# A change to a kernel

A Trainium2 kernel in raw Bass. Each change is traced through the code before it is run; then its result is given, and at the end why.

## The inputs

From the reference program:

~~~python
D_MODEL = 1024
BATCH = 1
SEQ = 512
DEPTH = 1
GLA_HEADS = 4
GLA_DK = 128
GLA_DV = 256
GLA_KW = GLA_HEADS * GLA_DK
GLA_VW = GLA_HEADS * GLA_DV
GATE_RANK = 16
GATE_NORMALIZER = 16.0
GLA_CHUNK = 64
CONV_WIDTH = 1024
CONV_GROUPS = 8
CONV_K = 3
PLE_DIM = 256
EPS = 1e-6
SPLITS = [GLA_KW, GLA_KW, GLA_VW, GLA_VW, GATE_RANK,
          CONV_WIDTH, CONV_WIDTH, CONV_WIDTH, CONV_WIDTH,
          D_MODEL, D_MODEL]
IN_COLS = sum(SPLITS)
MLSTM_HEADS = 4
MLSTM_DH = 128
MLSTM_W = MLSTM_HEADS * MLSTM_DH
MLSTM_CHUNK = 128
CONV_W = 5
N_MGATES = 4 * MLSTM_HEADS
DIFF_HEADS = 4
DIFF_DH = 64
DIFF_DV = 2 * DIFF_DH
DIFF_QK_W = DIFF_HEADS * 2 * DIFF_DH
DIFF_W = DIFF_HEADS * DIFF_DV
Q_BLOCK = 128
OFF_MQ = 0
OFF_MK = OFF_MQ + MLSTM_W
OFF_MV = OFF_MK + MLSTM_W
OFF_MO = OFF_MV + MLSTM_W
OFF_MG = OFF_MO + MLSTM_W
OFF_DQ = OFF_MG + N_MGATES
OFF_DK = OFF_DQ + DIFF_QK_W
OFF_DV = OFF_DK + DIFF_QK_W
OFF_GATE = OFF_DV + DIFF_W
N_BRANCH = 2
N_EXPERTS = 16
def setup_inputs(seed=0):
    out = dict(first_inputs(seed))
    for name, value in second_inputs(seed + 1).items():
        if name != "x":
            out[name + "_2"] = value
    return out
def setup_inputs(seed=0):
    import zlib
    import numpy as np
    out = dict(_drawn_inputs(seed))
    spreads = {}
    factors = {'b_merge': 8.0,
     'b_gk': 8.0,
     'gla_norm_g': 2.814,
     'norm_ple_g': 4.002,
     'norm_mix_g_2': 4.399,
     'conv_b_2': 63.433,
     'mlstm_norm_g_2': 24.998,
     'diff_norm_g_2': 8.0,
     'norm_ffn_g_2': 5.709,
     'norm_f_g_2': 31.003}
    for name, (base, spread) in spreads.items():
        noise = np.random.default_rng([zlib.crc32(name.encode()), seed]).standard_normal(out[name].shape)
        drawn = base * np.exp(spread * noise) if base else spread * noise
        out[name] = __import__('jax').numpy.asarray(drawn.astype(out[name].dtype))
    for name, factor in factors.items():
        out[name] = (out[name] * factor).astype(out[name].dtype)
    return out
~~~

## The kernel

This version passes the check below. Parts that the changes do not touch are left out, as marked.

~~~python
import math
from contextlib import ExitStack
import concourse.bass as bass
from concourse import mybir
F32 = mybir.dt.float32
F32R = mybir.dt.float32r
I32 = mybir.dt.int32
ALU = mybir.AluOpType
ACT = mybir.ActivationFunctionType
AX = mybir.AxisListType.X
P = 128
S = 512
TT = S // P
D = 1024
# ... lines 15 to 27 left out
NH, DDH, DDV = 4, 64, 128
LAM_INIT = 0.8 - 0.6 * math.exp(-0.3 * 0)
NE, CAP, FF = 16, 64, 2048
# ... lines 31 to 76 left out
        self.name, self.i, self.nk, self.bank, self.k0 = name, i, nk, bank, k0
# ... lines 78 to 92 left out
    def columns(name, i, w, off, bank=None):
# ... lines 94 to 100 left out
    def halves(name, w, banks=(None,)):
# ... lines 102 to 172 left out
    when, at = [], -1
# ... lines 174 to 180 left out
        at = max(at, -1 if n < SLOTS else want, free)
# ... lines 182 to 200 left out
class Steps:
    def __init__(self, sem, names, rounds=1):
        self.base = 0
        if isinstance(sem, Steps):
            self.base, sem = sem.base + sem.rounds * len(sem.names), sem.sem
        self.sem, self.names, self.rounds, self.next = sem, list(names), rounds, 0
        self.index = {n: k for k, n in enumerate(self.names)}
        assert len(self.index) == len(self.names)
    def done(self, instruction, name):
        assert self.next < len(self.names) * self.rounds, name
        want = self.names[self.next % len(self.names)]
        assert want == name, (name, want)
        self.next += 1
        instruction.then_inc(self.sem, 1)
    def count(self, name, i=0):
        return self.base + i * len(self.names) + (self.index[name] + 1)
def kernel_program(nc, xT_in, pT_in, table, tri_in, gla_mask_in, rstm_in, negm_in, m01_in, dist_in, tiles_in,
                   wgk_in, gkw_in, mgw_in, selg_in, diff_lam_2, w_router_2, experts_in, norm_f_g_2, x3_store, rows_store, out):
    ctx = ExitStack()
    with ctx:
        base = (nc.sbuf_base + 31) // 32 * 32
        def at(name, shape, kb, dt=F32):
            n = 4
            for d in shape[1:]:
                n *= d
            kb += 16 if kb >= 192 else 0
            assert base + kb * KB + n <= nc.sbuf_usable_end, (name, kb, n)
            return nc.alloc_sbuf_tensor_at(name, shape, dt, offset=base + int(kb * KB))
        def sem(name):
            return ctx.enter_context(nc.semaphore(name))
# ... lines 231 to 294 left out
        dgf = at("dgf", [P, TT, P], 200.5)
        rf = at("rf", [P, S], 202.5)
# ... lines 297 to 338 left out
        ring_a = at("ring_a", [P, RING_A + LATE, FF], 80)
        ring_b = at("ring_b", [P, RING_B, FF], 0)
        x2 = at("x2", [P, TT, D], 64)
# ... lines 342 to 348 stand in the diff
        selm = at("selm", [P, 32], 206.125)
        lg = at("lg", [P, TT, NE], 206.25)
        aff = at("aff", [P, TT, NE], 206.5)
        pos = at("pos", [P, TT, NE], 206.75)
        esm = at("esm", [P, 64], 207)
# ... lines 354 to 371 left out
        picks = at("picks", [P, TT, CAP], 205.5)
        pickg = at("pickg", [P, TT, 2, CAP], 197.5)
        hid = at("hid", [P, 2, S], 201.5)
# ... lines 375 to 380 stand in the diff
        ident = at("ident", [P, P], 192)
        ones = at("ones", [P, P], 192.5)
        vec = at("vec", [P, NVEC], 193)
        eps = at("eps", [P, 1], 193.625)
        warm = at("warm", [P, 1], 193.6875)
        gf2 = at("gf2", [P, KD], 193.75)
        sm = at("sm", [P, 64], 194)
        dsm = at("dsm", [P, 64], 194.25)
# ... lines 389 to 394 stand in the diff
        def glog(i):
            return glog_b[:, i, :] if i < 2 else glog_a[:, (0, 4, 5, 1, 2, 3)[i - 2], :]
# ... lines 397 to 409 left out
        set_pool = Steps(sem("constants"), ["eps", "ones", "reset1", "reset"])
        set_act = Steps(sem("setup_act"), ["warm", "root"])
        set_dve = Steps(sem("setup_dve"), ["gf2", "gks", "mgs"])
        u_act = Steps(sem("mix_act"), [f"hi{k}" for k in range(KD)] + [f"sq{k}" for k in range(KD)] + ["root"])
        u_dve = Steps(sem("mix_dve"), [f"lo{k}" for k in range(KD)] + [f"sum{k}" for k in range(5, KD)] + ["sum", "R"])
        u_pool = Steps(sem("mix_pool"), [f"sum{k}" for k in range(1, 4)])
        u_pe = Steps(sem("mix_pe"), ["sum"])
# ... lines 417 to 421 left out
        gk_dve = Steps(sem("gate_dve"), [f"min{h}" for h in range(GH)]
                       + [f"{a}{h}" for h in range(GH) for a in ("sum", "scan")])
# ... lines 424 to 431 left out
        ss_act = Steps(sem("gla_squares"), [f"ss{h}" for h in range(GH)] + ["root"], 4)
        rs_dve = Steps(sem("gla_rstd"), ["rstd"], 4)
# ... lines 434 to 445 left out
        o1_pool = Steps(u_pool, [f"sum{k}" for k in range(1, KD)])
        p_act = Steps(sem("p_act"), ["hi0", "hi1"])
        p_dve = Steps(sem("p_dve"), ["lo0", "lo1"])
        r_one = Steps(sem("ple_sum"), ["sum", "R"])
        pr_act = Steps(sem("ple_root"), ["root"])
        pr_dve = Steps(sem("ple_rstd"), ["rstd", "dg", "R"])
# ... lines 452 to 454 left out
        f_one = Steps(sem("final_sum"), ["sum", "gates", "R"])
        fn_act = Steps(pr_act, ["root"])
        fn_dve = Steps(pr_dve, ["ma", "mb", "v", "rstd", "dg", "R", "gates"])
# ... lines 458 to 470 left out
        r_dve = Steps(gk_dve, ["f", "lf", "bf", "bb", "c", "mf", "mb", "g0", "g1", "l0", "l1", "am",
                                        "mo0", "mo1", "mi", "mi0", "mi1", "s0", "s1", "gm", "mt", "a1", "a2",
                                        "a3", "spd"])
        r_act = Steps(gk_act, ["bias", "abs", "exp", "ln", "sp", "nm", "e1", "e2", "e3", "cols0", "cols1", "spb"])
# ... lines 475 to 492 left out
        f_ag = Steps(o1_dve, [f"ag{m}" for m in range(MH * TT)] + ["rstd"])
        f_act = Steps(dc_act, ["root", "sig"])
# ... lines 495 to 505 left out
        d_a = Steps(l_cs, ["rec", "rl", "p", "a"], 16)
# ... lines 507 to 509 left out
        d_q = Steps(ss_act, ["q0", "q1", "q2", "q3", "root"], 4)
        d_r = Steps(l_arg, ["rstd"], 4)
# ... lines 512 to 520 left out
        s_rw = sem("router_in")
        s_tri = sem("triangle_in")
        s_g = sem("gain_in")
# ... lines 524 to 530 stand in the diff
        s_ring = [sem(f"ring_in{s}") for s in range(RING + EXTRA + 1)]
        s_used = sem("ring_used")
        x_pe = Steps(sem("gather_pe"), ["gather", "xgTa", "xgT"], 16)
        x_act = Steps(sem("gather_act"), ["xga", "xg"], 16)
        x_dve = Steps(sem("gather_dve"), [f"picks{t}" for t in range(TT)] + ["pick", "xea", "xe"], 16)
# ... lines 536 to 548 stand in the diff
            return dsm[:, c:c + width]
        def state_chunks(d):
            return list(range(TT)) if d == 0 else list(range(TT))[::-1]
        def mrow(h, d):
            return 32 * d + h
        def turn(name, i, first, count):
            k = SLOT.get((name, i), -1) - first
            return k if SLOT.get((name, i)) is not None and 0 <= k < count else None
# ... lines 557 to 592 left out
        def _(sp):
# ... lines 594 to 598 left out
            def load_weights(first, last):
                for m in range(first, last):
                    g, n = MOVES[m]
                    if g == ONCE:
                        sp.wait_ge(t_pe.sem, t_pe.count("thrT"))
# ... lines 604 to 649 left out
                load_weights(RING_A + row + 3, RING_A + row + 4)
            sp.wait_ge(t_pe.sem, t_pe.count("x3"))
# ... lines 652 to 658 stand in the diff
                sp.dma_start(out[0, t * P:(t + 1) * P, :], fin[:, t, :]).then_inc(s_store[t % 2], 16)
            for t in range(2):
                sp.wait_ge(s_store[t], 32)
        @block.gpsimd
        def _(pool):
            set_pool.done(pool.memset(eps[:, :], EPS), "eps")
# ... lines 665 to 668 left out
            for k in range(1, 4):
                pool.wait_ge(u_act.sem, u_act.count(f"sq{k}"))
                if k > 1:
                    pool.wait_ge(u_pool.sem, u_pool.count(f"sum{k - 1}"))
                a = xsq[:, 0, :] if k == 1 else xacc[:, :]
                u_pool.done(pool.tensor_tensor(xacc[:, :], a, xsq[:, k, :], ALU.add), f"sum{k}")
            for k in range(1, KD):
                pool.wait_ge(o1_act.sem, o1_act.count(f"sq{k}"))
                if k > 1:
                    pool.wait_ge(o1_pool.sem, o1_pool.count(f"sum{k - 1}"))
                a = psq[:, 0, :] if k == 1 else pacc[:, :]
                o1_pool.done(pool.tensor_tensor(pacc[:, :], a, psq[:, k % 2, :], ALU.add), f"sum{k}")
# ... lines 681 to 707 left out
            t_pool.done(pool.memset(rwg[:, :, :], 0.0), "zero")
# ... lines 709 to 715 left out
            t_pool.done(pool.iota(iot[:, :], pattern=[[1, CAP]], base=1, channel_multiplier=0,
                                  allow_small_or_imprecise_dtypes=True), "iota")
# ... lines 718 to 724 stand in the diff
                            f"y{t}")
        @block.scalar
        def _(act):
            act.dma_start(vec[:, :], table[:, P:P + NVEC]).then_inc(s_vec, 16)
            act.dma_start(ident[:, :], table[:, 0:P]).then_inc(s_table, 16)
            act.wait_ge(set_pool.sem, set_pool.count("eps"))
            set_act.done(act.activation(warm[:, :], eps[:, :], ACT.Copy), "warm")
# ... lines 732 to 739 left out
            def evict(gr):
# ... lines 741 to 755 left out
                elif name in ("ga", "gc"):
# ... lines 757 to 759 left out
                    read1(gr, scr[c][:, 0:S], ACT.Sigmoid, bias=vcol("merge", 8 * c + i))
# ... lines 761 to 763 left out
                elif name == "out":
                    read_done(act, "out", i)
                    o1_act.done(act.activation(g_hi[:, i, :], x1[:, i, :], ACT.Copy, scale=vcol("ple", i)), f"hi{i}")
                    if i >= 3:
                        act.wait_ge(o1_pool.sem, o1_pool.count(f"sum{i - 2}"))
# ... lines 769 to 806 left out
            def convolved(n):
                act.wait_ge(mq_dve.sem, mq_dve.count("c4", n))
                mq_act.done(act.activation(mqkT[:, n, :], scr[1 + n % 2][:, 0:S], ACT.Silu, bias=vcol("cb2", n)), "silu")
# ... lines 810 to 852 left out
            def normed(i):
                act.wait_ge(rs_dve.sem, rs_dve.count("rstd", i))
# ... lines 855 to 875 left out
            def gate_rows():
                act.wait_ge(r_dve.sem, r_dve.count("s1"))
# ... lines 878 to 933 left out
            def biases(h):
# ... lines 935 to 939 left out
                d_al.done(act.activation(alih[:, :], alibi[:, :], ACT.Copy,
                                         scale=-(2.0 ** (-8 * (h + 1) / NH)) * DDH ** 0.5), "al")
            def attention(k):
# ... lines 943 to 954 left out
                if k >= 4 and (k - 4) % TT == TT - 1:
                    h = (k - 4) // TT
                    act.wait_ge(d_r.sem, d_r.count("rstd", h))
                    for c in range(TT):
                        d_od.done(act.activation(od[:, c, :], ps[:, 5 + h % 2, c * P:(c + 1) * P], ACT.Copy,
                                                 scale=dsm[:, 48 + c:49 + c]), f"o{c}")
# ... lines 961 to 973 left out
            def route_square(k):
                if k == 0:
                    act.wait_ge(do_lo.sem, do_lo.count("lo", NH - 1))
                elif k == 4:
                    act.wait_ge(t_pe.sem, t_pe.count("partA"))
                read_done(act, "out2", k)
                t_act.done(act.activation(rsq[:, k % 4, :], xT[:, k, :], ACT.Square), f"sq{k}")
            def chain(name, i):
# ... lines 982 to 991 left out
                elif (name, i) in GLA:
                    for what, n in GLA[name, i]:
# ... lines 994 to 997 left out
                        elif what == "D":
                            gated(n)
                elif (name, i) == ("proj", 4):
                    act.wait_ge(r_one.sem, r_one.count("sum"))
                    pr_act.done(act.activation(sm[:, 48:52], ps[:, 7, 0:TT], ACT.Sqrt, bias=eps[:, :], scale=1.0 / D), "root")
                elif (name, i) == ("dq", 0):
                    act.wait_ge(fn_dve.sem, fn_dve.count("v"))
                    fn_act.done(act.activation(sm[:, 48:56], sm[:, 48:56], ACT.Sqrt), "root")
# ... lines 1006 to 1052 left out
            for k in range(KD):
                act.wait_ge(s_xk[k // 2], 16)
                u_act.done(act.activation(u_hi[:, k, :], x_in[:, k, :], ACT.Copy, scale=vcol("mix", k)), f"hi{k}")
# ... lines 1056 to 1062 left out
            act.wait_ge(u_pe.sem, u_pe.count("sum"))
            act.wait_ge(set_pool.sem, set_pool.count("eps"))
            u_act.done(act.activation(R[:, :], ps[:, 7, :], ACT.Sqrt, bias=eps[:, :], scale=1.0 / D), "root")
            for gr in STREAM:
# ... lines 1067 to 1079 left out
                    k = gr.i
                    act.wait_ge(s_p, 16)
                    p_act.done(act.activation(pT_hi[:, k, :], pT_raw[:, k, :], ACT.Copy), f"hi{k}")
# ... lines 1083 to 1090 stand in the diff
            for t, b in enumerate((0, 4, 6, 0)):
                act.wait_ge(t_pe.sem, t_pe.count(f"x{t}"))
                t_act.done(act.activation(x2[:, t, :].rearrange("p (d c) -> p d c", d=2), ps[:, b:b + 2, :], ACT.Copy), f"x{t}")
            act.wait_ge(s_tri, 16)
            t_act.done(act.activation(tri_r[:, :], tri_raw[:, :], ACT.Copy), "tri")
            t_act.done(act.activation(ones_r[:, :], ones[:, :], ACT.Copy), "ones")
# ... lines 1097 to 1101 left out
            for e in range(NE - 1):
                used(act, e, 7)
                for q in range(2):
                    e_act.done(act.activation(hid[:, q, :], ps[:, q, :], ACT.Silu), f"s{q}")
                gathered(e + 1)
                act.wait_ge(e_pe.sem, e_pe.count("hT", e))
                e_act.done(act.activation(hidT[:, 0, :, :], ps[:, 6, :], ACT.Copy), "hT0")
                act.wait_ge(e_pe.sem, e_pe.count("place", e))
                e_act.done(act.activation(place[:, :], ps[:, 5, :], ACT.Copy), "place")
                used(act, e, 23)
                e_act.done(act.activation(ye[:, :], ps[:, 4, :], ACT.Copy), "ye")
            used(act, NE - 1, 7)
            for q in range(2):
                last_act.done(act.activation(hid[:, q, :], ps[:, q, :], ACT.Silu), f"s{q}")
            act.dma_start(gbc[:, :], norm_f_g_2.partition_broadcast(P)).then_inc(s_g, 16)
# ... lines 1117 to 1129 stand in the diff
                        z_act.done(act.activation(zsq[:, t, :], acc[:, t, 0:S], ACT.Square, accum_out=esm[:, 16 + t:17 + t]),
                                   f"l{t}")
            act.wait_ge(z_dve.sem, z_dve.count("bias"))
            for t, b in enumerate((6, 7, 0, 1)):
                if t != 2:
                    act.wait_ge(last_pe.sem, last_pe.count(f"r{t}"))
                    half = ps[:, b, :]
                else:
                    act.wait_ge(z_dve.sem, z_dve.count(f"all{t}"))
                    half = acc[:, t, S:D]
                z_act.done(act.activation(zsq[:, TT + t, :], half, ACT.Square, accum_out=esm[:, 24 + t:25 + t]), f"r{t}")
# ... lines 1141 to 1147 stand in the diff
        def _(dve):
            def split1(n):
                dve.wait_ge(t_hi, n + 1)
# ... lines 1151 to 1156 left out
            def low(out, value, high):
                return dve.tensor_tensor(out, value, high.bitcast(F32), ALU.subtract)
            def evict(gr):
# ... lines 1160 to 1189 left out
                elif name == "zc":
# ... lines 1191 to 1197 left out
                    cv_dve.done(low(yc_lo[:, i, :], y[:, 0:S], yc_hi[:, i, :]), "lo")
                    dve.wait_ge(cv_dve.sem, cv_dve.count("lo", i))
                elif name in ("ya", "yc"):
# ... lines 1201 to 1204 left out
                    if c:
# ... lines 1206 to 1209 left out
                        me_dve.done(low(e_lo[:, i, :], scr[3][:, 0:S], e_hi[:, i, :]), "lo")
# ... lines 1211 to 1220 left out
                elif name == "gate":
                    if i == 0:
                        dve.wait_ge(pr_act.sem, pr_act.count("root"))
                        link(pr_dve, dve.reciprocal(sm[:, 52:56], sm[:, 48:52]), "rstd")
# ... lines 1225 to 1280 left out
                elif name == "out2":
# ... lines 1282 to 1285 left out
                    if i == KD - 1:
                        dve.wait_ge(t_pe.sem, t_pe.count("partB"))
                        t_dve.done(dve.tensor_copy(lpart[:, :], ps[:, 2, :]), "part")
# ... lines 1289 to 1297 left out
            def log_gates():
# ... lines 1299 to 1302 left out
                for h in range(GH):
# ... lines 1304 to 1306 left out
                    dve.wait_ge(gk_dve.sem, gk_dve.count(f"sum{h}"))
# ... lines 1308 to 1340 left out
                a_dve.done(dve.copy_predicated(scoresT[:, :, :], gla_mask[:, :, :], tiles4(ps[:, 6, :])), "at")
# ... lines 1342 to 1351 left out
            def root(i):
                dve.wait_ge(ss_act.sem, ss_act.count("root", i))
# ... lines 1354 to 1369 left out
            def link(steps, ins, name):
                steps.done(ins, name)
                dve.wait_ge(steps.sem, steps.count(name))
# ... lines 1373 to 1377 left out
            def gate_forget():
                dve.wait_ge(r_act.sem, r_act.count("bias"))
# ... lines 1380 to 1406 left out
                link(r_dve, dve.tensor_tensor(sp_, g_, mi, ALU.add), "s0")
                link(r_dve, dve.tensor_tensor(sp_, sp_, mo, ALU.subtract), "s1")
# ... lines 1409 to 1422 left out
            def final_norm():
                dve.wait_ge(f_one.sem, f_one.count("sum"))
# ... lines 1425 to 1429 left out
                dve.wait_ge(fn_act.sem, fn_act.count("root"))
# ... lines 1431 to 1517 left out
            def mlstm_scale():
                dve.wait_ge(f_act.sem, f_act.count("root"))
# ... lines 1520 to 1545 left out
            def attention(k):
                if k >= 4 and (k - 4) % TT == TT - 1:
                    h = (k - 4) // TT
                    dve.wait_ge(d_q.sem, d_q.count("root", h))
                    d_r.done(dve.reciprocal(dsm[:, 48:52], dsm[:, 44:48]), "rstd")
                if k < ND:
# ... lines 1552 to 1557 left out
                    bias = alih[:, (TT - 1 - q) * P:(TT - 1 - q) * P + S]
# ... lines 1559 to 1563 left out
                if 0 <= k - 1 < ND:
# ... lines 1565 to 1567 left out
                    dve.wait_ge(d_a.sem, d_a.count("rec", n))
# ... lines 1569 to 1583 left out
            def chain(name, i):
# ... lines 1585 to 1633 left out
                elif (name, i) == ("ub", 3):
                    dve.wait_ge(t_pe.sem, t_pe.count("rf"))
                    link(t_dve, dve.tensor_copy(rf[:, :], ps[:, 2, :]), "rf")
# ... lines 1637 to 1653 left out
            def part(k):
# ... lines 1655 to 1673 left out
            for k in range(5, KD):
                dve.wait_ge(u_act.sem, u_act.count(f"sq{k}"))
                if k > 5:
                    dve.wait_ge(u_dve.sem, u_dve.count(f"sum{k - 1}"))
                u_dve.done(dve.tensor_tensor(xsq[:, 4, :], xsq[:, 4, :], xsq[:, k, :], ALU.add), f"sum{k}")
            for n in pre[3:]:
                if n == pre[4]:
                    dve.wait_ge(u_pool.sem, u_pool.count("sum3"))
                    dve.wait_ge(u_dve.sem, u_dve.count(f"sum{KD - 1}"))
                    u_dve.done(dve.tensor_tensor(xacc[:, :], xacc[:, :], xsq[:, 4, :], ALU.add), "sum")
                split1(n)
            dve.wait_ge(s_table, 16)
            dve.wait_ge(u_pe.sem, u_pe.count("sum"))
            dve.wait_ge(u_act.sem, u_act.count("root"))
            u_dve.done(dve.reciprocal(R[:, :], R[:, :]), "R")
            dve.wait_ge(u_dve.sem, u_dve.count("R"))
            for gr in STREAM:
# ... lines 1691 to 1703 left out
                if gr.name in ("q", "k"):
                    k = gr.g
                    part(k)
                    dve.wait_ge(h_act.sem, h_act.count(f"hi{k}"))
                    h_dve.done(low(n_lo[:, k, :], scr[2 + k % 2][:, 0:S], n_hi[:, k, :]), f"lo{k}")
# ... lines 1709 to 1711 left out
                if gr.name == "out" and gr.i < 2:
                    k = gr.i
                    dve.wait_ge(p_act.sem, p_act.count(f"hi{k}"))
                    p_dve.done(low(pT_lo[:, k, :], pT_raw[:, k, :], pT_hi[:, k, :]), f"lo{k}")
                if not early:
                    splits(gr)
                if (gr.name, gr.i) == ("gate", KD - 1):
                    gate_low(KD - 1)
# ... lines 1720 to 1727 stand in the diff
            link(t_dve, dve.reciprocal(esm[:, 8:12], esm[:, 4:8]), "rstd")
            link(t_dve, mul(lg[:, :, :], lg[:, :, :], per_token(8)), "lg")
            dve.wait_ge(t_act.sem, t_act.count("exp"))
            link(t_dve, dve.tensor_reduce(esm[:, 24:28], lg[:, :, :], AX, ALU.add), "sum")
            link(t_dve, dve.reciprocal(esm[:, 28:32], esm[:, 24:28]), "rec")
            dve.wait_ge(t_pool.sem, t_pool.count("inf"))
            t_dve.done(mul(affp[:, :, :, 0:NE].rearrange("p n h e -> p h n e"), lg[:, :, :].rearrange("p (h n) e -> p h n e", n=2),
                           esm[:, 28:32].rearrange("p (h n) -> p h n", n=2).unsqueeze(3).to_broadcast([P, 2, 2, NE])), "aff")
            t_dve.done(mul(aff[:, :, :], lg[:, :, :], per_token(28)), "affk")
            dve.wait_ge(t_pe.sem, t_pe.count("affT"))
            for n in range(CAP // 8):
                values = aw[:, :] if n else ps[0:64, 2, 0:S // 2]
                eight = top[:, 1 + 8 * n:9 + 8 * n]
                link(t_dve, dve.max(eight, values), f"top{n}")
                if n + 1 < CAP // 8:
                    link(t_dve, dve.match_replace(aw[:, :], eight, values, -1.0), f"rep{n}")
            link(t_dve, dve.tensor_copy(topb[:, :], top[32:64, :]), "topb")
            link(t_dve, dve.tensor_tensor(least[:, :], top[0:NE, :], topb[0:NE, ::-1], ALU.min), "least")
            link(t_dve, dve.tensor_reduce(thr[:, :], least[:, :], AX, ALU.max), "thr")
            dve.wait_ge(t_pe.sem, t_pe.count("thrT"))
            limit = ps[:, 3, 0:NE].unsqueeze(1).to_broadcast([P, TT, NE])
            t_dve.done(dve.tensor_tensor(chosen[:, 0, :, :], aff[:, :, :], limit, ALU.is_gt), "gt")
            t_dve.done(dve.tensor_tensor(chosen[:, 1, :, :], aff[:, :, :], limit, ALU.is_equal), "eq")
            dve.wait_ge(t_dve.sem, t_dve.count("gt"))
            t_dve.done(dve.tensor_reduce(gsum[:, :], chosen[:, 0, :, :].bitcast(F32).rearrange("p t e -> p e t"), AX, ALU.add), "gsum")
            dve.wait_ge(t_pe.sem, t_pe.count("count"))
            link(t_dve, mul(counted[:, :, :, :], chosen[:, :, :, :].bitcast(F32), ps[:, 2, 0:2 * TT * NE].rearrange(
                "p (a t e) -> p a t e", a=2, e=NE)), "counted")
            link(t_dve, dve.tensor_tensor(pos[:, :, :], counted[:, 0, :, :], counted[:, 1, :, :], ALU.add), "pos")
            dve.wait_ge(t_pool.sem, t_pool.count("iota"))
            gain = vec[:, col["ffn"]:col["ffn"] + KD].rearrange("p (h c) -> p c h", h=2).unsqueeze(3).to_broadcast([P, 4, 2, CAP])
            def choose(e):
                at = pos[:, :, e:e + 1].to_broadcast([P, TT, CAP])
                number = iot[:, :].unsqueeze(1).to_broadcast([P, TT, CAP])
                for t in range(TT):
                    x_dve.done(dve.tensor_scalar(picks[:, t, :], iot[:, :], pos[:, t, e:e + 1], esm[:, 8 + t:9 + t],
# ... lines 1764 to 1779 left out
            for e in range(NE):
                if e:
                    placed(e - 1)
                    dve.wait_ge(e_pe.sem, e_pe.count("place", e - 1))
                else:
                    used(dve, 0, ONCE)
                weight = aff[:, :, e:e + 1].to_broadcast([P, TT, CAP])
# ... lines 1787 to 1790 left out
                    dve.wait_ge(e_dve.sem, e_dve.count("pg1", e))
                    choose(e + 1)
                if e + 1 < NE:
# ... lines 1794 to 1800 stand in the diff
                    e_dve.done(mul(hid[:, q, :], hid[:, q, :], ps[:, 2 + q, :]), f"hid{q}")
                if e + 1 < NE:
                    dve.wait_ge(e_pe.sem, e_pe.count("hT", e))
                else:
                    dve.wait_ge(last_pe.sem, last_pe.count("hT1"))
# ... lines 1806 to 1811 stand in the diff
            dve.wait_ge(s_g, 16)
            for t in range(TT):
                dve.wait_ge(z_dve.sem, z_dve.count(f"sum{t}"))
                z_dve.done(mul(fin[:, t, 0:S], acc[:, t, 0:S], gbc[:, 0:S]), f"g{t}")
            dve.wait_ge(z_act.sem, z_act.count(f"l{TT - 1}"))
            z_dve.done(dve.tensor_scalar(esm[:, 28:32], esm[:, 16:20], 1 / D, EPS, ALU.mult, ALU.add), "bias")
            for t, b in enumerate((6, 7, 0, 1)):
                if t == 1:
                    dve.wait_ge(last_pe.sem, last_pe.count("r2"))
                    z_dve.done(dve.tensor_tensor(acc[:, 2, S:D], acc[:, 2, S:D], ps[:, 0, :], ALU.add), "all2")
                dve.wait_ge(z_act.sem, z_act.count(f"root{t}"))
                link(z_dve, dve.reciprocal(esm[:, 32 + t:33 + t], esm[:, 20 + t:21 + t]), f"rstd{t}")
                half = acc[:, t, S:D] if t == 2 else ps[:, b, :]
                z_dve.done(dve.scalar_tensor_tensor(out=fin[:, t, S:D], in0=half, scalar=esm[:, 32 + t:33 + t],
                                                    in1=gbc[:, S:D], op0=ALU.mult, op1=ALU.mult), f"y{t}")
        @block.tensor
        def _(pe):
            def group1(gr):
# ... lines 1830 to 1835 left out
                if (name, i) == ("k", 3):
                    pe.wait_ge(u_act.sem, u_act.count("root"))
# ... lines 1838 to 1869 left out
                if name in ("gk", "mg"):
# ... lines 1871 to 1876 left out
                    for k in range(KD):
# ... lines 1878 to 1880 left out
                        mm = pe.matmul(ps[c:c + 32, gr.bank, :], w[:, k, :], x[:, k, :], start=k < 4, stop=k >= 4,
                                       skip_group_check=True)
# ... lines 1883 to 1954 left out
                    pe.wait_ge(a_dve.sem, a_dve.count("at", i - 1))
# ... lines 1956 to 1965 left out
                pe.wait_ge(a_dve.sem, a_dve.count("at", i))
# ... lines 1967 to 1989 left out
                    pe.wait_ge(a_dve.sem, a_dve.count("at", i + 1))
# ... lines 1991 to 2105 left out
            def chain(name, i):
                if (name, i) == ("q", 2):
                    pe.wait_ge(u_dve.sem, u_dve.count("sum"))
# ... lines 2109 to 2121 left out
                elif (name, i) == ("proj", 4):
                    pe.wait_ge(o1_pool.sem, o1_pool.count(f"sum{KD - 1}"))
# ... lines 2124 to 2144 left out
                elif (name, i) == ("ub", 1):
                    pe.wait_ge(t_dve.sem, t_dve.count("dgf"))
# ... lines 2147 to 2159 left out
            def logits_part(rows, name):
# ... lines 2161 to 2164 left out
                for k in rows:
                    pe.wait_ge(t_act.sem, t_act.count(f"sq{k}"))
# ... lines 2167 to 2170 left out
            for gr in STREAM:
                group1(gr)
                chain(gr.name, gr.i)
                if (gr.name, gr.i) == ("out2", 5):
# ... lines 2175 to 2177 left out
                    pe.wait_ge(t_dve.sem, t_dve.count("rwg"))
# ... lines 2179 to 2184 left out
            def by_token(w, part, first):
                for t in range(TT):
                    tok = slice(t * P, (t + 1) * P)
                    mm = pe.matmul(ps[:, 3, t * 32:(t + 1) * 32], part[:, tok], w, start=first and t == 0, stop=True,
                                   skip_group_check=True)
                return mm
            pe.wait_ge(t_dve.sem, t_dve.count("part"))
# ... lines 2192 to 2194 left out
            pe.wait_ge(t_act.sem, t_act.count(f"sq{KD - 1}"))
# ... lines 2196 to 2198 left out
            pe.wait_ge(t_dve.sem, t_dve.count("aff"))
            for n in range(2):
                mm = pe.transpose(ps[0:64, 2, n * P:(n + 1) * P], affp[:, n, :, :].rearrange("p h e -> p (h e)"), ident[:, :])
            t_pe.done(mm, "affT")
            tokens_first(2, 6)
            pe.wait_ge(t_act.sem, t_act.count("x0"))
            tokens_first(3, 0)
            pe.wait_ge(t_dve.sem, t_dve.count("thr"))
            t_pe.done(pe.transpose(ps[:, 3, 0:NE], thr[:, 0:1].to_broadcast([NE, P]), ident[0:NE, 0:NE]), "thrT")
            pe.wait_ge(t_act.sem, t_act.count("ones"))
            pe.wait_ge(t_dve.sem, t_dve.count("eq"))
            both = ps[:, 2, 0:2 * TT * NE].rearrange("p (a t e) -> p a t e", a=2, e=NE)
            pe.matmul(both, tri_r[:, :], chosen[:, :, :, :], start=True, stop=False, skip_group_check=True)
            for t in range(TT - 1):
                pe.matmul(both[:, :, t + 1:, :], ones_r[:, :], chosen[:, :, t, :].unsqueeze(2).to_broadcast([P, 2, TT - 1 - t, NE]),
                          start=False, stop=False, skip_group_check=True)
            pe.wait_ge(t_dve.sem, t_dve.count("gsum"))
            t_pe.done(pe.matmul(both[:, 1, :, :], ones[:, :], gsum[:, :].unsqueeze(1).to_broadcast([P, TT, NE]),
                                start=False, stop=True, skip_group_check=True), "count")
            pe.wait_ge(t_act.sem, t_act.count(f"x{TT - 1}"))
            def gather(e):
                if e >= 2:
                    pe.wait_ge(e_dve.sem, e_dve.count("o1", e - 2))
                for t in range(TT):
                    pe.wait_ge(x_dve.sem, x_dve.count(f"picks{t}", e))
                    for d in range(2):
                        mm = pe.matmul(ps[d * CAP:(d + 1) * CAP, 5, :], picks[:, t, :], x2[:, t, d * S:(d + 1) * S],
                                       start=t == 0, stop=t == TT - 1, skip_group_check=True)
# ... lines 2227 to 2242 left out
            def put(e, t, d, bank, start):
                half = slice(d * CAP, (d + 1) * CAP)
                return pe.matmul(ps[:, bank, :], place[half, t * P:(t + 1) * P], ye[half, :], start=start, stop=True,
                                 skip_group_check=True)
            def placed(e):
                pe.wait_ge(e_act.sem, e_act.count("ye", e))
                for t, banks in enumerate(((6, 7), (4, 5), (2, 3), (6, 7))):
                    if t == 3:
                        pe.wait_ge(e_dve.sem, e_dve.count("o0", e))
                    for d in range(2):
                        mm = put(e, t, d, banks[d], True)
                    e_pe.done(mm, f"o{t}")
            def gate_up(e, n):
                m, k = n // KD, n % KD
                chunk(e, n)
                for q in range(2):
                    for half in range(2):
                        mm = pe.matmul(ps[half * CAP:(half + 1) * CAP, 2 * m + q, :], xe[:, k, :],
                                       slot(e, n)[:, (2 * q + half) * S:(2 * q + half + 1) * S],
                                       start=k == 0, stop=k == KD - 1, skip_group_check=True)
                mm.then_inc(s_used, 1)
            def down(e, i):
                n = 16 + i
                chunk(e, n)
                for j in range(2):
                    q, half, c = i // 4, i // 2 % 2, 2 * i % 4 + j
                    for d in range(2):
                        mm = pe.matmul(ps[d * CAP:(d + 1) * CAP, 4, :], hidT[:, q, c, half * CAP:(half + 1) * CAP],
                                       slot(e, n)[:, j * D + d * S:j * D + (d + 1) * S],
                                       start=i == 0 and j == 0, stop=i == 7 and j == 1, skip_group_check=True)
                mm.then_inc(s_used, 1)
            def last_down(i):
                chunk(NE - 1, 16 + i)
                for j in range(4):
                    n, half = i % 4 * 4 + j, j % 2
                    mm = pe.matmul(ps[half * CAP:(half + 1) * CAP, 4 + i // 4, :],
                                   hidT[:, n // 8, n % 4, n // 4 % 2 * CAP:(n // 4 % 2 + 1) * CAP],
                                   slot(NE - 1, 16 + i)[:, j * S:(j + 1) * S], start=n < 2, stop=n >= 14, skip_group_check=True)
                mm.then_inc(s_used, 1)
# ... lines 2282 to 2287 stand in the diff
                    k = i % 4 * 2 + j
                    for half in range(2):
                        mm = pe.matmul(ps[half * CAP:(half + 1) * CAP, 2 + i // 4, :], xe[:, k, :],
                                       slot(NE - 1, KD + i)[:, (2 * j + half) * S:(2 * j + half + 1) * S],
                                       start=k == 0, stop=k == KD - 1, skip_group_check=True)
# ... lines 2293 to 2299 left out
            def residual(t, d, bank):
                pe.matmul(ps[:, bank, :], ident[:, :], acc[:, t, d * S:(d + 1) * S], start=True, stop=False, skip_group_check=True)
            gather(0)
            gather_turned(0)
            for e in range(NE - 1):
# ... lines 2305 to 2323 left out
                pe.wait_ge(e_act.sem, e_act.count("hT0", e))
                pe.wait_ge(e_dve.sem, e_dve.count("hT1", e))
                for i in range(8):
                    if i == 6:
                        pe.wait_ge(x_dve.sem, x_dve.count("xe", e + 1))
                        e_pe.done(place_turned(e), "place")
# ... lines 2330 to 2334 left out
            for n in range(1, 2 * KD):
# ... lines 2336 to 2341 left out
                if n == 8:
                    pe.wait_ge(e_dve.sem, e_dve.count("o1", e - 1))
                    last_pe.done(place_turned(e), "place")
# ... lines 2345 to 2348 left out
                elif n == 13:
                    last_pe.done(hidden_turned(e, 2, (0,)), "hT0")
            pe.wait_ge(last_act.sem, last_act.count("hT0"))
            for i in range(8):
                if i == 2:
                    pe.wait_ge(e_dve.sem, e_dve.count("hT1", e))
                last_down(i)
                if i == 0:
# ... lines 2357 to 2368 stand in the diff
                last_pe.done(last_put(t, b, t == 2), f"r{t}")
def kernel(**inputs):
    import numpy as np
    import concourse.bacc as bacc
    from concourse.bass_utils import run_bass_kernel_spmd
    def columns(w, off, n=P):
        k = w.shape[0] // P
        part = np.zeros((P, KD, P), np.float32)
        part[:, 0:k, 0:n] = w[:, off:off + n].reshape(k, P, n).transpose(1, 0, 2)
        return part.reshape(P, KD * P)
# ... lines 2379 to 2388 left out
    def narrow(w, offsets, n):
        part = np.zeros((P, KD, 32), np.float32)
        for m, off in enumerate(offsets):
            part[:, :, m * n:(m + 1) * n] = w[:, off:off + n].reshape(KD, P, n).transpose(1, 0, 2)
        return part
# ... lines 2394 to 2408 left out
    def slot_rows(g):
        e, n = divmod(g, PER)
        if e == NE - 1 and KD <= n < 16:
            q, i = divmod(n - KD, 4)
            part = inputs["w_up_e_2"][0, e, i * 2 * P:(i + 1) * 2 * P, q * D:(q + 1) * D]
            return part.reshape(2, P, D).transpose(1, 0, 2).reshape(P, FF)
        if n < 16:
            return inputs[("w_gate_e_2", "w_up_e_2")[n // 8]][0, e, n % 8 * P:(n % 8 + 1) * P]
        if e == NE - 1:
            d, i = divmod(n - 16, 4)
            part = inputs["w_down_e_2"][0, e, i * S:(i + 1) * S, d * S:(d + 1) * S]
            return part.reshape(4, P, S).transpose(1, 0, 2).reshape(P, FF)
        return inputs["w_down_e_2"][0, e, (n - 16) * 2 * P:(n - 15) * 2 * P].reshape(2, P, D).transpose(1, 0, 2).reshape(P, FF)
# ... lines 2422 to 2472 left out
~~~

## The check

Each version is built for the chip and then run in the instruction-level simulator with its race detector on. The run must end, and the outputs must be finite and agree with the reference within bounds. A version can fail by a data race, a semaphore race, a deadlock, NaN or inf, wrong values, a read of memory that it has not written, or a refusal by the build. The simulator fills memory that was never written with NaN and refuses most reads of bytes that still belong to an earlier tile. The race detector takes semaphore waits and drains, with what follows from them, as order. Queue order serves between TensorE's matmuls and transposes, except in the row-tile case below; on another engine it does not order a compute instruction's write after an earlier compute instruction's read, whatever the distance. It also counts as data races, when nothing orders them, two engines on one PSUM bank and 32-partition quadrant, reads included; two matmuls from different row tiles of one tiling mode into one bank and quadrant; and two Pool instructions in which different Q7 cores both read or both write the same 16 partitions, the cores being counted from each operand's start partition. A wait on an engine's compute instruction covers its earlier compute instructions. Most reads of SBUF or PSUM bytes last written under another tensor's name are refused, padding included.

## Change 1, to the kernel above

~~~diff
--- before.py
+++ after.py
@@ -342,7 +342,6 @@
         acc = at("acc", [P, TT, D], 48)
         rsq = at("rsq", [P, 4, S], 194.5)
         lpart = at("lpart", [P, S], 202.5)
-        lraw = at("lraw", [P, TT, 32], 198.5)
         rwg = at("rwg", [P, KD, 32], 204.5)
         rw = at("rw", [P, KD, NE], 205.5)
         one16 = at("one16", [P, 32], 206)
@@ -375,6 +374,10 @@
         hidT = at("hidT", [P, 2, 4, P], 201.5)
         ye = at("ye", [P, S], 199.5)
         place = at("place", [P, S], 197.5)
+        place_hi = at("place_hi", [P, S], 64, F32R)
+        place_lo = at("place_lo", [P, S], 66, F32R)
+        ye_hi = at("ye_hi", [P, 2, S], 68, F32R)
+        ye_lo = at("ye_lo", [P, 2, S], 72, F32R)
         zsq = at("zsq", [P, 2 * TT, S], 32)
         gbc = at("gbc", [P, D], 160)
         fin = at("fin", [P, TT, D], 16)
@@ -389,6 +392,7 @@
         m01 = at("m01", [P, 2, P], 206.6875)
         scr = [at(f"scr{n}", [P, S + 4], 194.5 + 2.03125 * n) for n in range(5)]
         ps = ctx.enter_context(nc.psum_tensor("ps", [P, 8, S], F32))
+        logits = ps[:, 3, 0:TT * 32].rearrange("p (t c) -> p t c", c=32)
         col = COL
         def vcol(name, k=0):
             return vec[:, col[name] + k:col[name] + k + 1]
@@ -524,7 +528,7 @@
         t_pe = Steps(sem("route_pe"), ["rf", "partA", "partB", "logits", "x0", "x1", "affT", "x2", "x3", "thrT", "count"])
         t_act = Steps(sem("route_act"), [f"sq{k}" for k in range(KD)] + ["root", "exp"] + [f"x{t}" for t in range(TT)]
                       + ["tri", "ones"])
-        t_dve = Steps(sem("route_dve"), ["dgf", "rf", "rwg", "part", "raw", "mx", "sub", "rstd", "lg", "sum", "rec", "aff", "affk"]
+        t_dve = Steps(sem("route_dve"), ["dgf", "rf", "rwg", "part", "mx", "sub", "rstd", "lg", "sum", "rec", "aff", "affk"]
                       + [f"{a}{n}" for n in range(CAP // 8) for a in ("top", "rep")][:-1]
                       + ["topb", "least", "thr", "gt", "eq", "gsum", "counted", "pos"])
         t_pool = Steps(sem("route_pool"), ["zero", "zero1", "one", "sel1", "sel2", "sel3", "iota", "pad", "inf"])
@@ -536,13 +540,14 @@
         e_pe = Steps(sem("expert_pe"), ["hT", "place", "o0", "o1", "o2", "o3"], 15)
         e_act = Steps(sem("expert_act"), ["s0", "s1", "hT0", "place", "ye"], 15)
         last_pe = Steps(e_pe, ["place", "hT0", "hT1"] + [f"{a}{t}" for a in "lr" for t in range(TT)])
-        last_act = Steps(e_act, ["s0", "s1", "place", "hT0", "ye0", "ye1"])
+        last_act = Steps(e_act, ["s0", "s1", "place", "place_hi", "hT0", "ye0", "ye1"])
         e_dve = Steps(sem("expert_dve"), ["pg0", "pg1", "hid0", "hid1", "hT1", "o0", "o1", "o2", "o3"], 16)
+        last_dve = Steps(sem("last_dve"), ["place_lo", "ye_lo0"])
         z_act = Steps(sem("final_act"), ["warm"] + [f"l{t}" for t in range(TT)]
-                      + [f"{a}{t}" for t in range(TT) for a in ("r", "root")] + ["y2", "y3"])
+                      + [f"{a}{t}" for t in range(TT) for a in ("r", "root")] + ["y3"])
         z_dve = Steps(sem("final_dve"), [f"{a}{t}" for a in ("sum", "g") for t in range(TT)] + ["bias"]
                       + ["rstd0", "y0", "all2", "rstd1", "y1", "rstd2", "y2", "rstd3", "y3"])
-        z_pool = Steps(sem("final_pool"), ["y0", "y1"])
+        z_pool = Steps(sem("final_pool"), ["y0", "y1", "y2"])
         s_store = [sem(f"stored{t}") for t in range(2)]
         def small(n, at, width):
             c = 12 + n % 2 * 12 + at
@@ -652,7 +657,7 @@
             load_weights(RING - LATE, len(MOVES))
             for t in range(TT):
                 sp.wait_ge(z_dve.sem, z_dve.count(f"y{t}"))
-                if t < 2:
+                if t < 3:
                     sp.wait_ge(z_pool.sem, z_pool.count(f"y{t}"))
                 else:
                     sp.wait_ge(z_act.sem, z_act.count(f"y{t}"))
@@ -718,7 +723,7 @@
             pool.wait_ge(t_pe.sem, t_pe.count("logits"))
             t_pool.done(pool.memset(affp[:, :, :, NE:32], 0.0), "pad")
             t_pool.done(pool.memset(top[:, 0:1], BIG), "inf")
-            for t in range(2):
+            for t in range(3):
                 pool.wait_ge(z_dve.sem, z_dve.count(f"rstd{t}"))
                 pool.wait_ge(z_dve.sem, z_dve.count(f"g{t}"))
                 z_pool.done(pool.tensor_tensor(fin[:, t, 0:S], fin[:, t, 0:S], esm[:, 32 + t:33 + t].to_broadcast([P, S]), ALU.mult),
@@ -1083,8 +1088,8 @@
                 chain(gr.name, gr.i)
             act.wait_ge(set_act.sem, set_act.count("warm"))
             set_act.done(act.activation(warm[:, :], eps[:, :], ACT.Sqrt), "root")
-            act.wait_ge(t_dve.sem, t_dve.count("raw"))
-            t_act.done(act.activation(esm[:, 4:8], lraw[:, :, NE], ACT.Sqrt, bias=eps[:, :], scale=1 / D), "root")
+            act.wait_ge(t_pe.sem, t_pe.count("logits"))
+            t_act.done(act.activation(esm[:, 4:8], logits[:, :, NE], ACT.Sqrt, bias=eps[:, :], scale=1 / D), "root")
             act.dma_start(tri_raw[:, :], tri_in[:, :]).then_inc(s_tri, 16)
             act.wait_ge(t_dve.sem, t_dve.count("lg"))
             t_act.done(act.activation(lg[:, :, :], lg[:, :, :], ACT.Exp), "exp")
@@ -1117,13 +1122,14 @@
             z_act.done(act.activation(esm[:, 40:41], eps[:, :], ACT.Sqrt), "warm")
             act.wait_ge(last_pe.sem, last_pe.count("place"))
             last_act.done(act.activation(place[:, :], ps[:, 5, :], ACT.Copy), "place")
+            last_act.done(act.activation(place_hi[:, :], ps[:, 5, :], ACT.Copy), "place_hi")
             act.wait_ge(last_pe.sem, last_pe.count("hT0"))
             last_act.done(act.activation(hidT[:, 0, :, :], ps[:, 2, :], ACT.Copy), "hT0")
             for d in range(2):
                 used(act, NE - 1, 19 + 4 * d)
                 if d:
                     act.wait_ge(last_pe.sem, last_pe.count(f"l{TT - 1}"))
-                last_act.done(act.activation(ye[:, :], ps[:, 4 + d, :], ACT.Copy), f"ye{d}")
+                last_act.done(act.activation(ye_hi[:, d, :] if d == 0 else ye[:, :], ps[:, 4 + d, :], ACT.Copy), f"ye{d}")
                 if d == 0:
                     for t in range(TT):
                         act.wait_ge(z_dve.sem, z_dve.count(f"sum{t}"))
@@ -1141,7 +1147,7 @@
                 act.wait_ge(z_act.sem, z_act.count(f"r{t}"))
                 z_act.done(act.activation(esm[:, 20 + t:21 + t], esm[:, 24 + t:25 + t], ACT.Sqrt, bias=esm[:, 28 + t:29 + t],
                                           scale=1 / D), f"root{t}")
-            for t in (2, 3):
+            for t in (3,):
                 act.wait_ge(z_dve.sem, z_dve.count(f"rstd{t}"))
                 z_act.done(act.activation(fin[:, t, 0:S], fin[:, t, 0:S], ACT.Copy, scale=esm[:, 32 + t:33 + t]), f"y{t}")
         @block.vector
@@ -1720,8 +1726,7 @@
             def per_token(c):
                 return esm[:, c:c + 4].unsqueeze(2).to_broadcast([P, TT, NE])
             dve.wait_ge(t_pe.sem, t_pe.count("logits"))
-            link(t_dve, dve.tensor_copy(lraw[:, :, :], ps[:, 3, 0:TT * 32].rearrange("p (t c) -> p t c", c=32)), "raw")
-            raw = lraw[:, :, 0:NE]
+            raw = logits[:, :, 0:NE]
             link(t_dve, dve.tensor_reduce(esm[:, 12:16], raw, AX, ALU.max), "mx")
             link(t_dve, dve.tensor_tensor(lg[:, :, :], raw, per_token(12), ALU.subtract), "sub")
             dve.wait_ge(t_act.sem, t_act.count("root"))
@@ -1794,7 +1799,8 @@
                     used(dve, e, 15)
                     dve.wait_ge(e_act.sem, e_act.count("s1", e))
                 else:
-                    dve.wait_ge(last_act.sem, last_act.count("s1"))
+                    dve.wait_ge(last_act.sem, last_act.count("place_hi"))
+                    last_dve.done(low(place_lo[:, :], place[:, :], place_hi[:, :]), "place_lo")
                 for q in range(2):
                     if e + 1 == NE:
                         used(dve, e, 11 + 4 * q)
@@ -1806,6 +1812,8 @@
                 e_dve.done(dve.tensor_copy(hidT[:, 1, :, :], tiles4(ps[:, 7 if e + 1 < NE else 3, :])), "hT1")
                 if e + 1 < NE:
                     entered(e + 1)
+            dve.wait_ge(last_act.sem, last_act.count("ye0"))
+            last_dve.done(low(ye_lo[:, 0, :], ps[:, 4, :], ye_hi[:, 0, :]), "ye_lo0")
             for t, b in enumerate((2, 3, 2, 3)):
                 dve.wait_ge(last_pe.sem, last_pe.count(f"l{t}"))
                 z_dve.done(dve.tensor_tensor(acc[:, t, 0:S], acc[:, t, 0:S], ps[:, b, :], ALU.add), f"sum{t}")
@@ -2282,6 +2290,14 @@
             def last_put(t, bank, start):
                 return pe.matmul(ps[:, bank, :], place[:, t * P:(t + 1) * P], ye[:, :], start=start, stop=True,
                                  skip_group_check=True)
+            def high_puts(d, tokens, banks, kept):
+                for t, bank in zip(tokens, banks):
+                    for part in (place_hi, place_lo):
+                        pe.matmul(ps[:, bank, :], part[:, t * P:(t + 1) * P], ye_hi[:, d, :], start=bank not in kept and part is place_hi,
+                                  stop=False, skip_group_check=True)
+            def low_put(d, t, bank):
+                return pe.matmul(ps[:, bank, :], place_hi[:, t * P:(t + 1) * P], ye_lo[:, d, :], start=False, stop=True,
+                                 skip_group_check=True)
             def last_up(i):
                 chunk(NE - 1, KD + i)
                 for j in range(2):
@@ -2357,12 +2373,16 @@
                     last_pe.done(hidden_turned(e, 2, (1,)), "hT1")
                 elif i == 4:
                     pe.wait_ge(last_act.sem, last_act.count("ye0"))
-                    last_pe.done(last_put(0, 2, True), "l0")
-                    last_pe.done(last_put(1, 3, True), "l1")
+                    pe.wait_ge(last_dve.sem, last_dve.count("place_lo"))
+                    high_puts(0, (0, 1), (2, 3), ())
+                    pe.wait_ge(last_dve.sem, last_dve.count("ye_lo0"))
+                    for t in range(2):
+                        last_pe.done(low_put(0, t, 2 + t), f"l{t}")
                 elif i == 5:
                     for t in (2, 3):
                         pe.wait_ge(z_dve.sem, z_dve.count(f"sum{t - 2}"))
-                        last_pe.done(last_put(t, t, True), f"l{t}")
+                        high_puts(0, (t,), (t,), ())
+                        last_pe.done(low_put(0, t, t), f"l{t}")
             residual(3, 1, 1)
             pe.wait_ge(last_act.sem, last_act.count("ye1"))
             for t, b in enumerate((6, 7, 0, 1)):
~~~

### Trace

1. The hunks, in order.
- a. `lraw` (KB 198.5) is removed.
- b. New F32R tensors: `place_hi` KB 64, `place_lo` KB 66, `ye_hi` KB 68, `ye_lo` KB 72.
- c. `logits` is a view of `ps[:, 3, 0:128]` as [P, 4, 32]: bank 3, all partitions.
- d. `t_dve` loses "raw".
- e. `last_act` gains "place_hi"; new semaphore `last_dve`; `z_act` loses "y2"; `z_pool` gains "y2".
- f. SP waits on `z_pool` for t < 3.
- g. Pool scales `fin[:, t, 0:S]` for t = 0..2.
- h. ACT's "root" waits on `t_pe` "logits" and reads `logits[:, :, NE]`.
- i. ACT copies bank 5 into `place_hi`; "ye0" writes `ye_hi[:, 0, :]`.
- j. ACT's final scaling is t = 3 only.
- k. DVE's copy into `lraw` is removed; `raw` is `logits[:, :, 0:NE]`.
- l. DVE, last expert: waits on "place_hi", writes `place_lo`.
- m. DVE waits on "ye0", reads bank 4, writes `ye_lo[:, 0, :]`.
- n. New `high_puts` and `low_put`.
- o. "l0".."l3" come from these, banks 2 and 3.

2. Hunks c, d, h, k: what goes with the removed block. Before, DVE waited on "logits", made the copy out of bank 3, and `link` raised "raw" on its completion and waited for it. ACT had `act.wait_ge(t_dve.sem, t_dve.count("raw"))`. So ACT's "root", and DVE's "mx" and "sub", read SBUF `lraw` only, after the single PSUM read had finished. Two waits vanish: DVE's own on "raw", and ACT's on `t_dve`.

3. The readers of bank 3 after the change. "logits" is the fourth name of `t_pe`, count 4.
- ACT: `act.wait_ge(t_pe.sem, t_pe.count("logits"))`, then `act.activation(esm[:, 4:8], logits[:, :, NE], ACT.Sqrt, ...)`. It reads columns 16, 48, 80, 112 of bank 3 on 128 partitions.
- DVE: `dve.wait_ge(t_pe.sem, t_pe.count("logits"))`, then `dve.tensor_reduce(esm[:, 12:16], raw, AX, ALU.max)` ("mx", `t_dve` count 5) and `dve.tensor_tensor(lg[:, :, :], raw, per_token(12), ALU.subtract)` ("sub", count 6). Both read columns 0..15, 32..47, 64..79, 96..111 of bank 3 on 128 partitions.
Both engines are ordered after the writer `by_token` if "logits" sits on its last matmul; those lines are left out.

4. Is ACT's read ordered against DVE's two reads? DVE side: its wait on ACT is `dve.wait_ge(t_act.sem, t_act.count("root"))`, and it stands after "sub", so neither "mx" nor "sub" is behind "root". ACT side: the next wait on DVE is `act.wait_ge(t_dve.sem, t_dve.count("lg"))`, after "root". Could an earlier ACT wait already cover "mx"? Just before "root" ACT runs `chain` for the stream and the `warm` Sqrt. DVE's "mx" comes after DVE's whole stream loop and after "logits", and "logits" itself needs `t_act` "sq7" and `t_dve` "part" (count 4) from the stream. The printed waits on `t_dve` ahead of "root" reach nothing beyond "part". Both engines are released by the same increment, `t_pe` = 4, with no edge between them in either direction.

5. Do disjoint columns save it? The Trainium skill, "PSUM — Partial Sum Buffer", states that ScalarE and VectorE on one bank and quadrant at once collide, read against read included, and whether they touch the same bytes or different columns. The check counts the same pairing as a data race. Here the bank is 3 and all four quadrants are shared. Finding: an unordered ACT read and DVE read of bank 3, missing an edge on every schedule.

6. Operand legality for h and k. "sub" has one PSUM input (`raw`) and one SBUF input (`esm`); "mx" has one. ACT reading fp32 PSUM with a step of 32 elements stays inside one partition's bank row. The later writer of bank 3, "thrT", waits on `t_dve` "thr", which follows DVE's wait on "root", so both readers are finished by then. `tokens_first` is left out; ACT's list `(0, 4, 6, 0)` reads banks 0-1, 4-5, 6-7, not 3.

7. Hunk b, addresses. `place_hi` 64..66, `place_lo` 66..68, `ye_hi` 68..72, `ye_lo` 72..76 KB: inside `x2` (64..80), above `acc` (48..64), below `ring_a` (80). The last reader of `x2` printed is `gather(15)` on PE. ACT writes `place_hi` after `last_pe` "place", a later PE instruction than that gather, so the wait covers it. `place_lo` follows "place_hi", `ye_hi` follows it on ACT behind `used(act, NE - 1, 19)`, `ye_lo` follows "ye0". The filling of `acc` from `x2` is not printed. Only index d = 0 of `ye_hi` and `ye_lo` is written, and every call passes d = 0, so no unwritten half is read.

8. Hunks i, l, bank 5. `last_act` base is 75: s0 76, s1 77, place 78, place_hi 79, hT0 80, ye0 81, ye1 82. DVE's wait for 79 covers "s1" and "place", so `low(place_lo, place, place_hi)` sees both inputs. Bank 5 is next written by `last_down(4)`; PE has waited on "hT0" (80) before the loop, which covers both copies. Deadlock? ACT's "place_hi" needs PE "place" at n = 8, which needs `e_dve` "o1" of expert 14, issued by `placed(14)` ahead of DVE's new wait. No cycle on the printed lines.

9. Hunk m, bank 4. `last_down(0..3)` write bank 4, `last_down(4..7)` bank 5. ACT reads bank 4 after `used(..., 19)`; DVE reads it after "ye0" completes, so the two readers are in sequence. No printed PE write to bank 4 follows. ACT's next instruction after "ye0" waits on "sum0", which DVE issues after "ye_lo0"; "sum0" needs "l0", which needs "ye_lo0": a chain, not a loop.

10. Hunks n, o, accumulation. At i = 4: bank 2 gets hi·hi with start, lo·hi, then bank 3 the same, then `low_put` adds hi·lo to each and raises "l0", "l1". The start on bank 3 clears only that bank's bits, so bank 2's group survives. Last earlier readers: ACT "hT0" of bank 2 (covered by 81), DVE "hT1" of bank 3 (waited at i = 2). At i = 5, t = 2 waits "sum0" before bank 2, t = 3 waits "sum1" before bank 3. "ye1" writes `ye` after "l3". The dropped term lo·lo is small. How the builder rounds ACT and DVE writes to F32R the Trainium skill does not say.

11. Hunks e, f, g, j. Pool t = 2 waits "rstd2" and "g2", both DVE. SP t = 0..2 waits `z_pool` 1, 2, 3 and t = 3 waits `z_act` "y3". `z_act` order: warm, l0..l3, r/root pairs, y3, matching the names. ACT's "y3" waits "rstd3", which covers "g3". Pool's three instructions start at partition 0 on every operand, so each core keeps its own 16 partitions. DVE "y2" writes `fin[:, 2, S:D]`, disjoint from Pool's half.

12. Weighing. Steps 6 to 11 show no fault in the printed lines. Steps 4 and 5 show ACT's "root" and DVE's "mx" and "sub" on bank 3 with no order between them, certain on every schedule and met at routing, before any expert code runs. The forecast is a data race, a PSUM bank conflict on bank 3.

Verdict before the run: it fails with a data race (chance of passing: 3 in 100).

### Result

The version failed with a data race.

~~~text
PsumBankConflict: PSUM bank conflict (core 0): Activation READ(ps) and the earlier DVE READ(ps) both use PSUM bank 3, partitions 0-31, and nothing orders them: the earlier instruction is DVE instruction #908 and engine Activation is only synchronized with DVE instructions through #907.
Prior Instruction I-4287 : DVE TensorReduce wait:S[route_pe]>=4 out=[dt.float32@esm_170_set+12:[[64, 128], [1, 4]]] in=[dt.float32@ps_set+1536:[[4096, 128], [32, 4], [1, 16]]] op=AluOpType.max axis=AxisListType.X  update:S[route_dve]++1
Current Instruction I-2178 : ACT Activation wait:S[route_pe]>=4 out=[dt.float32@esm_170_set+4:[[64, 128], [1, 4]]] in=[dt.float32@ps_set+1552:[[4096, 128], [32, 4]], dt.float32@eps_205_set:[[1, 128], [1, 1]], 0.0009765625, 0] func=ActivationFunctionType.Sqrt  update:S[route_act]++1
~~~

## Trying a fix

Steps 4 and 5 found this fault. DVE instruction #908 is "mx" (I-4287), ACT's read is "root" (I-2178), and both wait only for `route_pe` >= 4. A wait on "sub", count 6, orders "root" after both DVE reads of bank 3.

~~~diff
--- before.py
+++ after.py
@@ -1089,5 +1089,5 @@
             act.wait_ge(set_act.sem, set_act.count("warm"))
             set_act.done(act.activation(warm[:, :], eps[:, :], ACT.Sqrt), "root")
-            act.wait_ge(t_pe.sem, t_pe.count("logits"))
+            act.wait_ge(t_dve.sem, t_dve.count("sub"))
             t_act.done(act.activation(esm[:, 4:8], logits[:, :, NE], ACT.Sqrt, bias=eps[:, :], scale=1 / D), "root")
             act.dma_start(tri_raw[:, :], tri_in[:, :]).then_inc(s_tri, 16)
~~~

DVE waits for "logits" before "mx", so a wait on "sub" also puts "root" behind the matmuls. DVE waits for "root" only after "sub", so no cycle forms, and "thrT" stays behind all three readers. No count or address changes. The remaining risk is a later fault that the first one hid, such as another user of KB 64 to 76 in left-out lines or the F32R products; nothing printed shows one, so a pass is likely. Chance of passing: 86 in 100.

The patched version passed the check.

The run confirms that the wait on "sub" is enough for the check; the patched version was not run on a chip. It cures the fault: ACT's read follows both DVE reads. Every hunk of the change stays except ACT's direct wait on "logits", and "root" can no longer overlap "mx" or "sub". By the code, ordering both DVE reads behind ACT's would also serve. The F32R split was not tested alone.

## Why change 1 failed

The rule comes from the check and from the Trainium skill, "PSUM — Partial Sum Buffer", which agree that reads count too: two engines' accesses to one bank and quadrant collide when they overlap, and the check reports them when nothing orders them. Before the change the copy into `lraw` was the one read of the logits in PSUM, and "raw" released the SBUF readers.

A chip could be harmed: by that page, overlapping reads raise `PSUM_COLLISION` (status 1004) and mostly return wrong data (not run).

The trace in hindsight. Steps 4 and 5 decided it, and both hold.

Step 4's claim that the waits on `t_dve` ahead of "root" "reach nothing beyond "part"" was made of the printed waits; the message shows that the left-out stream lines held none that reached the reduce either.

Steps 3, 6 and 7 rested on left-out lines ("logits", `tokens_first`, the filling of `acc`). The patched version keeps those and the F32R splits, so the simulator accepts them; chip rounding is not run.

To carry over. When a staging copy out of PSUM is removed and its readers are pointed at the bank itself, list every engine that now reads that bank and quadrant and find what orders each two engines' reads, directly or through a chain of waits. A shared wait on the matmul, read-only access and disjoint columns do not order them.
